# A change to a kernel

A Trainium2 kernel in raw Bass. Each change is traced through the code before it is run; then its result is given, and at the end why.

## The inputs

From the reference program:

~~~python
D_MODEL = 1024
BATCH = 1
SEQ = 512
DEPTH = 1
DEC_BATCH = 8
DEC_SEQ = 4
PAST_LEN = 2048
PAGE_SIZE = 128
HEAD_DIM = 64
D_ATT = D_MODEL
N_ATT_HEADS = D_ATT // HEAD_DIM
D_SSM = D_MODEL
N_SSM_HEADS = D_SSM // HEAD_DIM
N_SSM_GROUPS = 2
D_STATE = 128
CONV_WIDTH = 4
CONV_DIM = D_SSM + 2 * N_SSM_GROUPS * D_STATE
SSD_CHUNK = 128
D_MIX = D_ATT + D_SSM
DILATED_CONFIGS = ((128, 1), (512, 4), (2048, 16))
MAX_WINDOW = 2048
ATT_BLOCK = 128
PEER_HEADS = 8
PEER_NKEYS = 128
PEER_EXPERTS = PEER_NKEYS * PEER_NKEYS
PEER_TOPK = 16
PEER_DKEY = 256
PEER_BLOCK = 128
LN_EPS = 1e-5
RMS_EPS = 1e-5
ALPHA = (2 * DEPTH) ** 0.25
BETA = (8 * DEPTH) ** -0.25
Q_OFF = 0
K_OFF = D_ATT
V_OFF = 2 * D_ATT
Z_OFF = 3 * D_ATT
XBC_OFF = Z_OFF + D_SSM
DT_OFF = XBC_OFF + CONV_DIM
N_IN = DT_OFF + N_SSM_HEADS
kernel_name = 'hybrid_ssd_dilated_peer_step'
~~~

The reference program's inputs, by name, type and shape:

~~~text
x_prompt: float32 [1, 512, 1024]
x_sample: float32 [8, 4, 1024]
cache_k: float32 [1, 8, 2048, 16, 64]
cache_v: float32 [1, 8, 2048, 16, 64]
state_conv: float32 [1, 8, 3, 1536]
state_ssm: float32 [1, 8, 16, 64, 128]
w_in: float32 [1, 1024, 5648]
conv_w: float32 [1, 1536, 4]
conv_b: float32 [1, 1536]
dt_bias: float32 [1, 16]
a_log: float32 [1, 16]
d_skip: float32 [1, 16]
ssm_norm_g: float32 [1, 1024]
w_out: float32 [1, 2048, 1024]
ln1_g: float32 [1, 1024]
ln1_b: float32 [1, 1024]
peer_wq: float32 [1, 1024, 2048]
peer_keys: float32 [1, 2, 128, 128]
peer_u: float32 [1, 16384, 1024]
peer_v: float32 [1, 16384, 1024]
ln2_g: float32 [1, 1024]
ln2_b: float32 [1, 1024]
~~~

## The kernel

This version passes the check below. Parts that the changes do not touch are left out, as marked.

~~~python
import math
from contextlib import ExitStack
import numpy as np
import concourse.bass as bass
from concourse import mybir
F32 = mybir.dt.float32
U32 = mybir.dt.uint32
F32R = mybir.dt.float32r
I32 = mybir.dt.int32
ALU = mybir.AluOpType
ACT = mybir.ActivationFunctionType
AX = mybir.AxisListType
P = 128
D = 1024
# ... lines 15 to 20 left out
TILES = QT + 1
# ... lines 22 to 32 left out
PH, PK, TOPK = 8, 128, 16
SLOTS = PH * TOPK
# ... lines 35 to 37 left out
SLAB = 32
GRP = 4
DT = 3
DEN = DT * P
FOLD = P // NS
RING = 8
SLOTS_S = SLOTS // FOLD
# ... lines 45 to 61 left out
def constants():
# ... lines 63 to 86 left out
    at, parts = {}, []
    n = 0
    for name, a in cols.items():
        at[name] = (n, a.shape[1])
# ... lines 91 to 93 left out
CONST_AT, CONST_TABLE, PROMPT_BIAS, SAMPLE_BIAS = constants()
# ... lines 95 to 97 left out
        self.sem, self.base, self.n = sem, 0, 0
# ... lines 99 to 102 left out
    def wait(self, eng):
        eng.wait_ge(self.sem, self.base + self.n)
    def enter(self, i, per):
        self.outer, self.per = self.base + self.n, per
# ... lines 107 to 110 left out
def layer(nc, t):
    ctx = ExitStack()
    with ctx:
        def sem(name):
            return ctx.enter_context(nc.semaphore(name))
# ... lines 116 to 131 left out
        def cut(at, *dims):
            n = int(np.prod(dims))
            assert at * KW + n <= 206 * KW, (at, dims)
            return shaped(arena[:, int(at * KW):int(at * KW) + n], dims)
# ... lines 136 to 140 left out
        def const(name):
            at, w = CONST_AT[name]
# ... lines 143 to 184 left out
        bank = ctx.enter_context(nc.psum_tensor("bank", [P, 8, 512], F32))
# ... lines 186 to 209 left out
        def copy_cache(sp, side, x):
# ... lines 211 to 213 left out
            sp.dma_start(cutout(t[dst], 0), cutout(t[src], NT * D)).then_inc(copied, 16)
# ... lines 215 to 233 left out
        def act_project(act):
            for c in range(DC):
                act.wait_ge(x_in[c // 4], 16)
                act.copy(xs[0][:, c, 0:TOK], xraw[:, c]).then_inc(x_hi, 1)
            act.wait_ge(dtw_in, 32)
            act.copy(dtw[0], dtw_raw).then_inc(x_hi, 1)
            def hi(x, s, free):
                act.wait_ge(w_raw[s], x * 16 + 16)
                act.wait_ge(*free)
                act.copy(ws[0][:, s], wraw[:, s]).then_inc(w_hi, 1)
# ... lines 244 to 255 left out
        def pool_project(pool):
# ... lines 257 to 259 left out
            for k in range(2):
                pool.tensor_copy(xs[k][:, :, TOK:], nothing.unsqueeze(1).to_broadcast([P, DC, TPAD - TOK])).then_inc(x_pad, 1)
            pool.memset(xbc[:, :, 0:3], 0.0).then_inc(zeroed, 1)
            pool.memset(dt, 0.0).then_inc(zeroed, 1)
            with pool.Fori(0, BLOCKS // 4) as x:
                for s in range(4):
                    pool.wait_ge(w_hi, x * 4 + (s + 1))
                    pool.tensor_tensor(ws[1][:, s], wraw[:, s], ws[0][:, s].bitcast(F32), ALU.subtract).then_inc(w_lo, 1)
        def dve_split_x(dve):
            for c in range(DC):
                dve.wait_ge(x_hi, c + 1)
                dve.tensor_tensor(xs[1][:, c, 0:TOK], xraw[:, c], xs[0][:, c, 0:TOK].bitcast(F32), ALU.subtract).then_inc(x_lo, 1)
            dve.wait_ge(x_hi, DC + 1)
            dve.tensor_tensor(dtw[1], dtw_raw, dtw[0].bitcast(F32), ALU.subtract).then_inc(x_lo, 1)
# ... lines 274 to 303 left out
        def dve_project(dve):
# ... lines 305 to 321 left out
            with dve.Fori(0, VG // 2) as x:
                for n in range(2 * TILES):
                    s, i = n // TILES, n % TILES
                    dve.wait_ge(rows_ready, x * 10 + (n + 1))
                    dve.tensor_copy(vz[0:rows(i), i, bass.ds(x * 512 + s * 256, 256)], bank[0:rows(i), 4 + n % 2, 0:2 * P]).then_inc(rows_kept, 1)
        after = {}
# ... lines 328 to 353 left out
        def act_dt(act):
            act.wait_ge(dve_chain.sem, after["abs"])
            act.activation(tmpa, tmpa, ACT.Exp, scale=-1.0).then_inc(dt_made, 1)
            act.activation(negA, alog, ACT.Exp).then_inc(dt_made, 1)
            act.wait_ge(dve_chain.sem, after["ratio"])
# ... lines 359 to 386 left out
        def silu(act, f):
            act.wait_ge(dve_chain.sem, f * (2 * CW) + (after["conv0"] + 2 * CW))
            n = silu_slot[0] % 3 % 2
            silu_slot[0] += 1
            act.activation(xc[:, bass.ds(f, 1)].rearrange("p o n -> p (o n)"), ctmp[:, n], ACT.Silu).then_inc(silu_done, 1)
        silu_slot = [0]
        def sp_states(sp):
            sp.wait_ge(feat_kept, FT + 2)
            store(sp, t["o_kT"], qk[:, 8:16])
            sp.wait_ge(dve_chain.sem, after["ext"])
# ... lines 397 to 400 left out
            sp.dma_start(t["o_vs"], vz[0:NS, QT, 0:D]).then_inc(vs_stored, 16)
# ... lines 402 to 417 left out
        def pool_stage(pool):
            pool.wait_ge(rows_ready, VG * TILES)
            def pair(p, s):
                for dst, lo in ((qst, 0), (kst, 8)):
                    pool.tensor_copy(dst[:, s], qk[:, bass.ds(p + lo, 1), 0:SEQ].rearrange("p o n -> p (o n)")).then_inc(staged, 1)
# ... lines 423 to 429 left out
        def pe_attend(pe):
# ... lines 431 to 434 left out
            pe.wait_ge(dve_chain.sem, after["dA"])
            def scores(n, s, r, i, u):
# ... lines 437 to 442 left out
            def turn(n, s, r, i, u):
                pe.wait_ge(exp_done, u + 3)
                pe.wait_ge(pt_kept, u + 1)
                for kt in range(i + 1):
                    mm = pe.transpose(bank[:, 2 + n % 2, kt * P:(kt + 1) * P], pst[:, n % 2, kt * P:(kt + 1) * P], ident)
                mm.then_inc(turned, 1)
            def values(n, s, r, i, u):
# ... lines 450 to 472 left out
        def dve_attend(dve):
            dve.sem_inc(s_free, 2)
            dve.sem_inc(att_kept, 2)
            def bias(n, s, r, i, u):
# ... lines 477 to 481 left out
                dve.scalar_tensor_tensor(sst[:, n % 2, 0:k], bank[:, n % 2, 0:k], E ** -0.5, bst[:, r, SEQ - k:SEQ],
                                         ALU.mult, ALU.add).then_inc(s_free, 1)
                dve.wait_ge(s_free, u + 3)
                dve.tensor_reduce(nmax[:, n % 4:n % 4 + 1], sst[:, n % 2, 0:k], AX.X, ALU.max, negate=True).then_inc(max_ready, 1)
            def norm(n, s, r, i, u):
# ... lines 487 to 490 left out
                dve.tensor_scalar(att[:, i, bass.ds(pp * (4 * E) + (2 * s + r) * E, E)], bank[:, 4 + n % 2, 0:E],
                                  rden[:, n % 4:n % 4 + 1], None, ALU.mult).then_inc(att_kept, 1)
# ... lines 493 to 501 left out
        def act_attend(act):
            act.sem_inc(exp_done, 2)
            act.sem_inc(pt_kept, 2)
            def exp(n, s, r, i, u):
# ... lines 506 to 508 left out
                act.activation(pst[:, n % 2, 0:k], sst[:, n % 2, 0:k], ACT.Exp, bias=nmax[:, n % 4:n % 4 + 1],
                               accum_out=den[:, n % 4:n % 4 + 1]).then_inc(exp_done, 1)
            def keep(n, s, r, i, u):
# ... lines 512 to 514 left out
                act.copy(ptst[:, n % 2, 0:k], bank[:, 2 + n % 2, 0:k]).then_inc(pt_kept, 1)
# ... lines 516 to 522 left out
            for n in range(2 * QT):
                i, c0 = n // 2, 4 * (n % 2)
                act.wait_ge(attT_ready, n + 1)
                act.copy(mixT[:, c0:c0 + 4, i * P:(i + 1) * P], bank[:, 6 + n % 2, :].rearrange("p (c n) -> p c n", c=4)).then_inc(attT_kept, 1)
# ... lines 527 to 534 left out
        def sp_samples(sp):
            sp.wait_ge(rows_kept, VG * TILES + 2)
            sp.wait_ge(silu_done, XF + 1)
            def keys_of(b0, first):
                for h in range(2):
                    if not first:
                        sp.wait_ge(k_used, b0 * 2 + (h + 3))
                    sp.dma_start(kring[:, h], t["cache_kT"][bass.ds(b0, 1), h].rearrange("b p c n -> p (b c) n")).then_inc(k_in[h], 16)
# ... lines 543 to 558 left out
        def dve_samples(dve):
# ... lines 560 to 564 left out
            def place_q(s, b):
                dve.wait_ge(k_used, b * 2 + 2)
                for r in range(2):
                    dve.tensor_copy(by_chunk(qflat[s][E * r:E * r + E], r),
                                    qk[E * r:E * r + E, 0:DC, bass.ds(b * NT + SEQ, NT)].rearrange("p (g c) n -> p g c n", g=2)).then_inc(qd_ready, 1)
            def soft(b):
# ... lines 571 to 574 left out
                dve.scalar_tensor_tensor(sdec[:, KEYS:KALL], bank[:, 2, 0:NT], E ** -0.5, sbias[:, KEYS:KALL],
                                         ALU.mult, ALU.add).then_inc(d_biased, 1)
# ... lines 577 to 581 left out
                dve.tensor_scalar(sdec, sdec, rden[:, 0:1], None, ALU.mult).then_inc(d_scaled, 1)
# ... lines 583 to 591 left out
            def between(b, s, more=True):
                soft(b)
                if more:
                    place_q(s, b + 2)
                keep(b - 1)
                rows_out(b)
# ... lines 598 to 611 left out
        def act_samples(act):
            act.sem_inc(d_kept, 1)
            def exp(b):
                act.wait_ge(d_max, b + 1)
                act.activation(sdec, sdec, ACT.Exp, bias=nmax[:, 0:1], accum_out=den[:, 0:1]).then_inc(d_exp, 1)
            def keep(b):
# ... lines 618 to 620 left out
                act.copy(ptnew[0:NT], bank[0:NT, 5, 3 * P:4 * P]).then_inc(d_kept, 1)
            act.wait_ge(ks_turned, 1)
            act.copy(ksam.rearrange("p (b n) -> p b n", b=2), bank[0:NS, 6:8, :]).then_inc(ks_kept, 1)
            def values_of(b0, first):
                for n, (lo, hi, dst) in enumerate(((0, 3, vring[:, 0:3]), (3, 6, vring[:, 3:6]), (6, 7, vring2))):
                    if not first:
                        act.wait_ge(v_used, b0 * KB + (hi - KB))
                    act.dma_start(dst, t["cache_v"][bass.ds(b0, 1), lo:hi].rearrange("b k p n -> p (b k) n")).then_inc(v_in[n], 16)
                if not first:
                    act.wait_ge(d_pv, b0 + 1)
                act.dma_start(vnew[0:NT], t["o_vs"][bass.ds(b0 * NT, NT)]).then_inc(vnew_in, 16)
# ... lines 632 to 643 left out
        def pe_samples(pe):
# ... lines 645 to 648 left out
            def scores(b, s):
# ... lines 650 to 662 left out
            def tail(b, s):
                pe.wait_ge(d_scaled, b + 1)
                pe.wait_ge(d_kept, b + 1)
                for kb in range(KB):
                    turn = pe.matmul if kb % 4 == 0 else pe.transpose
# ... lines 668 to 714 left out
            def wait(self, eng, i, name):
                eng.wait_ge(self.sem, self.counts[i, name])
# ... lines 717 to 767 left out
        def pool_ssd_run(pool):
            pool.wait_ge(d_out, 3 + 2 * NB)
            pool.wait_ge(dve_chain.sem, after["dA"])
# ... lines 771 to 789 left out
        def pe_ssd_run(pe):
            pe.wait_ge(d_out, 3 + 2 * NB)
            pe.wait_ge(silu_done, XF + 1)
            for i in range(TILES):
# ... lines 794 to 825 left out
                if i == 0:
                    pe.wait_ge(dve_chain.sem, after["dA"])
# ... lines 828 to 876 left out
        def act_ssd_run(act):
            act.wait_ge(d_out, 3 + 2 * NB)
            for i in range(TILES):
# ... lines 880 to 914 left out
                for g in range(GR):
                    act_ssd.count_done(i, f"sq{g}", act.activation(yu[0:r, g * 512:(g + 1) * 512], yb[0:r, g * 512:(g + 1) * 512], ACT.Square,
                                                               accum_out=ssq[0:r, g:g + 1]))
# ... lines 918 to 922 left out
        def dve_ssd_run(dve):
            dve.wait_ge(normg_in, 16)
            dve.wait_ge(consts_in, 96)
            for i in range(TILES):
# ... lines 927 to 962 left out
                else:
                    for b in seqs:
# ... lines 965 to 971 left out
                        dve_ssd.count_done(i, f"hn{b}", dve.tensor_tensor(by_head(hn[:, b % 2], P), by_head(hn[:, b % 2], P), two_banks(4, P), ALU.add))
# ... lines 973 to 975 left out
                dve_ssd.count_done(i, "t_inter", dve.tensor_tensor(by_head(yb, r), two_banks(0, r), per_head(eacs[0:r], r), ALU.mult))
                dve_ssd.wait(dve, i, "t_inter")
                pe_ssd.wait(dve, i, "y3")
                dve_ssd.count_done(i, "y_add", dve.tensor_tensor(by_head(yb, r), by_head(yb, r), two_banks(6, r), ALU.add))
                if i:
                    act_ssd.wait(dve, i - 1, "sq1")
                dve_ssd.count_done(i, "xD", dve.tensor_tensor(by_head(yu, r), by_head(xtok, r), per_head(dskip[0:r], r), ALU.mult))
                dve_ssd.wait(dve, i, "xD")
                dve_ssd.count_done(i, "y_full", dve.tensor_tensor(yb[0:r], yb[0:r], yu[0:r], ALU.add))
                dve_ssd.wait(dve, i, "y_full")
                act_ssd.wait(dve, i, "zsilu")
                dve_ssd.count_done(i, "u", dve.tensor_tensor(yb[0:r], yb[0:r], zs[0:r], ALU.mult))
                act_ssd.wait(dve, i, "sq1")
                dve_ssd.count_done(i, "var", dve.tensor_scalar(rstd[0:r], ssq[0:r], 1.0 / 512, EPS, ALU.mult, ALU.add))
# ... lines 990 to 994 left out
                for g in range(GR):
                    c = slice(g * 512, (g + 1) * 512)
                    dve_ssd.count_done(i, f"n{g}", dve.scalar_tensor_tensor(yo[0:r, c], yb[0:r, c], rstd[0:r, g:g + 1], normg[0:r, c], ALU.mult, ALU.mult))
# ... lines 998 to 1000 left out
        wout = cut(10, 16, D)
        h1 = cut(186, TILES, D)
        hh = overlay(169, DC, TOK, kind=F32R), overlay(142, DC, TOK, kind=F32R)
        xres, lng, lnb, hpre = cut(118, 2, D), cut(126, D), cut(130, D), cut(134, 2, D)
# ... lines 1005 to 1010 left out
        def layer_norm(dve, n, i, dst, work, g, b, product, loaded):
            r, s, step = rows(i), n % 2, ln_step
            x, residual = work[0:r, s], loaded()
            step(dve.scalar_tensor_tensor(x.rearrange("p (b n) -> p b n", b=2), residual.rearrange("p (b n) -> p b n", b=2), ALPHA,
                                          product, ALU.mult, ALU.add))
# ... lines 1016 to 1022 left out
            step(dve.tensor_scalar(mv[0:r, s, 1:2], mv[0:r, s, 1:2], EPS, None, ALU.add))
# ... lines 1024 to 1027 left out
            step(dve.tensor_scalar(x, x, mv[0:r, s, 0:1], mv[0:r, s, 1:2], ALU.subtract, ALU.mult))
            step.wait(dve)
            step(dve.tensor_tensor(x, x, g[0:r], ALU.mult))
            step.wait(dve)
            step(dve.tensor_tensor(dst, x, b[0:r], ALU.add))
# ... lines 1033 to 1062 left out
        def turn_h(pe, i):
# ... lines 1064 to 1066 left out
            for c in range(DC):
                mm = pe.transpose(bank[:, 4 + c // 4, (c % 4) * P:(c % 4) * P + rows(i)], h1[0:rows(i), i, c * P:(c + 1) * P],
# ... lines 1069 to 1073 left out
        def low_h(dve, i):
            for k in range(2):
                dve.wait_ge(h_hi, 2 * i + k + 1)
                hi, lo = (x[:, 4 * k:4 * k + 4, i * P:i * P + rows(i)] for x in hh)
                dve.tensor_tensor(lo, turned_h(i, k), hi.bitcast(F32), ALU.subtract).then_inc(h_lo, 1)
        def dve_out(dve):
            dve.wait_ge(ln_in, 32)
            act_ssd.wait(dve, QT, "last_kept")
            for i in range(TILES):
# ... lines 1083 to 1086 left out
                layer_norm(dve, i, i, h1[0:rows(i), i], hpre, lng, lnb, bank[0:rows(i), 2 * (i % 2):2 * (i % 2) + 2, :], loaded)
# ... lines 1088 to 1090 left out
        def act_out(act):
            for i in range(TILES):
                act_root(act, i, i)
                for k in range(2):
                    act.wait_ge(h_turned, 2 * i + k + 1)
                    act.copy(hh[0][:, 4 * k:4 * k + 4, i * P:i * P + rows(i)], turned_h(i, k)).then_inc(h_hi, 1)
            act.wait_ge(ln_step.sem, lnm["out", QT])
            for g in range(1, FOLD):
                act.dma_start(h1[g * NS:(g + 1) * NS, QT], h1[0:NS, QT]).then_inc(h_folded, 16)
        h_folded = sem("h_folded")
        QF = 2 * PH
        qT, skT = cut(66, 2, TOK), cut(74, 2, P)
        uraw = [overlay(at, DC, P) for at in (75, 79, 159, 163)]
        us = overlay(84, 4, DC, P, kind=F32R), overlay(50, 4, DC, P, kind=F32R)
        u_in, u_hi, u_lo = [sem(f"u_in{s}") for s in range(4)], sem("u_hi"), sem("u_lo")
        sall = cut(10, TILES, QF, PK)
        skT_in = sem("skT_in")
        q_ready, q_kept, s_ready, s_kept = (sem(n) for n in ("q_ready", "q_kept", "s_ready", "s_kept"))
        sall_zeroed = sem("sall_zeroed")
        def sp_query(sp):
# ... lines 1111 to 1115 left out
            with sp.Fori(1, QF // 4) as k:
                for s in range(4):
                    sp.wait_ge(u_lo, k * 4 + (s - 3))
                    sp.dma_start(uraw[s], t["peer_wq"][bass.ds(k * 4 + s, 1)].rearrange("f p c n -> p (f c) n")).then_inc(u_in[s], 16)
        def hi_of(act, s, q):
            act.wait_ge(u_in[s], q * 16 + 16)
            act.copy(us[0][:, s], uraw[s]).then_inc(u_hi, 1)
        def pool_query(pool):
            pool.wait_ge(mixed, TILES)
            pool.memset(sall[:, QT], 0.0).then_inc(sall_zeroed, 1)
# ... lines 1126 to 1134 stand in the diff
            pe.wait_ge(h_lo, 2 * TILES)
            pe.wait_ge(skT_in, 16)
            pe.wait_ge(ln_step.sem, lnm["out", QT])
            pe.sem_inc(s_ready, 2)
            def query(f, s):
                pe.wait_ge(u_lo, f + 1)
                pe.wait_ge(q_kept, f + 1)
# ... lines 1142 to 1146 left out
            def score(f, s):
                pe.wait_ge(q_kept, f + 3)
                pe.wait_ge(s_kept, f * 2 + 2)
# ... lines 1150 to 1153 left out
            with pe.Fori(0, QF // 4) as k:
# ... lines 1155 to 1159 left out
        def act_query(act):
# ... lines 1161 to 1164 left out
            with act.Fori(0, QF // 4) as k:
                for s in range(4):
# ... lines 1167 to 1169 left out
                    act.copy(qT[:, s % 2].rearrange("p (h n) -> p h n", h=2), bank[:, 2 * (s % 2):2 * (s % 2) + 2, 0:HALF]).then_inc(q_kept, 1)
                    hi_of(act, s, k + 1)
        def dve_query(dve):
            dve.sem_inc(s_kept, 4)
            dve.wait_ge(sall_zeroed, 1)
            with dve.Fori(0, QF // 4) as k:
                for s in range(4):
                    f = k * 4 + s
                    dve.wait_ge(s_ready, f + 3)
                    dve.tensor_copy(sall[:, 0:QT, bass.ds(f, 1)].rearrange("p i o n -> p i (o n)"),
                                    bank[:, 4 + 2 * (s % 2), :].rearrange("p (i n) -> p i n", n=P)).then_inc(s_kept, 1)
                    dve.tensor_copy(sall[0:NS, QT, bass.ds(f, 1)].rearrange("p o n -> p (o n)"), bank[0:NS, 5 + 2 * (s % 2), 0:P]).then_inc(s_kept, 1)
        K8 = 8
# ... lines 1183 to 1192 stand in the diff
        slotT = cut(133, 3, DEN)
# ... lines 1194 to 1202 stand in the diff
            step = topk
            dve.wait_ge(s_kept, 2 * QF + 4)
            NEGBIG = -3.0e38
            fences = []
            def fence():
# ... lines 1208 to 1244 stand in the diff
                if kept is not None:
                    dve.wait_ge(ch_turned, kept)
                iv = si.rearrange("p (h s) k -> p h s k", s=2)
                for side in range(2):
                    step(dve.tensor_tensor(hot, caf[:, side].unsqueeze(3).to_broadcast([P, PH, TOPK, TOPK]),
                                           const("iota")[:, 0:TOPK].unsqueeze(1).unsqueeze(1).to_broadcast([P, PH, TOPK, TOPK]), ALU.is_equal))
                    step.wait(dve)
                    step(dve.tensor_tensor(hot, hot, iv[:, :, side].unsqueeze(2).to_broadcast([P, PH, TOPK, TOPK]), ALU.mult))
                    step.wait(dve)
                    step(dve.tensor_reduce(chosen[:, side].rearrange("p (h k) -> p h k", k=TOPK), hot, AX.X, ALU.add))
                    step.wait(dve)
                dve.wait_ge(gate_exp, exps)
                step(dve.tensor_reduce(hsum, cv2, AX.X, ALU.add))
                step.wait(dve)
                step(dve.reciprocal(hrec, hsum))
                step.wait(dve)
                step(dve.tensor_tensor(chosen[:, 2].rearrange("p (h k) -> p h k", k=TOPK), cv2,
                                       hrec.unsqueeze(2).to_broadcast([P, PH, TOPK]), ALU.mult))
                step.wait(dve)
                return shifted
            for s, (i, r, to, gates) in enumerate(((DT, P, rows3, gate3), (QT, NS, rows4, gate4))):
                shifted = tile(sall[:, i], s + 1, None)
                if s == 0:
                    after["shifted_sparse"] = shifted
                step(dve.scalar_tensor_tensor(to[0:r], chosen[0:r, 0], float(PK), chosen[0:r, 1], ALU.mult, ALU.add))
# ... lines 1270 to 1278 stand in the diff
        EARLY, SLABS = AHEAD * TILES, DEN // SLAB
        assert EARLY + SLABS * GRP == PK
        LEAD = 3
        slab = [cut(10, PK, SLAB), cut(26, PK, SLAB)]
        aring = cut(66, 4, DEN)
        hot_a, hot_b = cut(100, 2, 4, P), cut(104, 2, 4, P)
        gring = [cut(108 + 4 * r, D) for r in range(6)] + [cut(42, D), cut(46, D)]
# ... lines 1286 to 1290 left out
        folded = sem("folded")
        row_in = [sem(f"row_in{r}") for r in range(RING)]
        row_done = sem("row_done")
        GS = SLAB // 4
        GROUPS = PK // GRP
        UROWS = SLOTS + SLOTS_S
        def pool_gather(pool):
# ... lines 1298 to 1306 stand in the diff
                pool.indirect_dma_start(gring[g % RING], None, table, bass.IndirectOffsetOnAxis(ap=at, axis=0)).then_inc(row_in[g % RING], 16)
        def sp_up(sp):
            for s in range(4):
                sp.sem_inc(a_stored[s], 16)
            for s in range(2):
                sp.sem_inc(slab_stored[s], 16)
            def fetch(a, s, free):
                sp.wait_ge(*free)
                sp.dma_start(uraw[s], t["peer_u"][bass.ds(a, 1)].rearrange("a p c n -> p (a c) n")).then_inc(u_in[s], 16)
            def keep(a, s, g):
                sp.wait_ge(gelu_done, a + 5)
                sp.dma_start(t["act"][bass.ds(g, 1), :, s].rearrange("g p n -> p (g n)"), aring[:, s]).then_inc(a_stored[s], 16)
            for s in range(4):
                fetch(s, s, (u_lo, s + (QF - 3)))
            with sp.Fori(0, EARLY // 4) as x:
                for s in range(4):
                    fetch(x * 4 + (s + 4), s, (u_lo, x * 4 + (s + QF + 1)))
                    keep(x * 4 + s, s, x)
            def keep_slab(n, s):
                sp.wait_ge(g_kept, n * GS + (GS + 2))
                sp.dma_start(t["gate"][bass.ds(n, 1)].rearrange("s p a n -> p (s a) n"), slab[s]).then_inc(slab_stored[s], 16)
            def last_rows(n, first=False, more=True):
                for s in range(4):
                    if more:
                        a = n * 4 + (EARLY + s + 4)
                        fetch(a, s, (u_lo, QF + EARLY + s + 1) if first and s < LEAD else (u_lo2, n * 4 + (s + 1 - LEAD)))
                    keep(n * 4 + (EARLY + s), s, n + EARLY // 4)
# ... lines 1334 to 1340 left out
            sp.wait_ge(slab_stored[0], 16 * (1 + SLABS // 2))
            for k in range(GRP):
                sp_rows(sp, 0, 0, k)
            sp.wait_ge(hot_ready, DEN // 4)
            for s in range(4):
                sp.wait_ge(a_stored[s], 32)
            sp_gelus(sp, 0, 0)
# ... lines 1348 to 1353 stand in the diff
            def gelu(a, s, q):
                act.wait_ge(u_done, a + 1)
                act.wait_ge(a_stored[s], q * 16 + 16)
                act.activation(aring[:, s], bank[:, s, 0:DEN], ACT.Gelu).then_inc(gelu_done, 1)
            def block(i, shifted):
                for n in range(AHEAD):
                    a, q = i * AHEAD + n, i * (AHEAD // 4) + n // 4
                    gelu(a, n % 4, q)
                    hi_of(act, n % 4, q + (QF // 4 + 1))
                    if n == AHEAD - 3:
                        act.wait_ge(topk.sem, shifted)
                        act.activation(cv2, cv2, ACT.Exp).then_inc(gate_exp, 1)
            with act.Fori(0, 2) as i:
                block(i, i * SPARSE_TILE + after["shifted_sparse"])
            with act.Fori(0, DT) as i:
                block(i + 2, i * PER_TILE + after["shifted"])
                act.wait_ge(ch_turned, i + 2)
                act.copy(slotT[:, :, bass.ds(i * P, P)], bank[:, 6, 0:3 * P].rearrange("p (j n) -> p j n", j=3)).then_inc(ch_kept, 1)
            act.wait_ge(topk.sem, after["sparse"])
# ... lines 1373 to 1375 left out
            def last_rows(n, sl, more=True):
                for s in range(4):
                    a, q = n * 4 + (EARLY + s), n + EARLY // 4
                    gelu(a, s, q)
                    if more:
                        hi_of(act, s, q + (QF // 4 + 1))
                    for par in range(2):
                        act.wait_ge(g_done, n * GS + (2 * s + par + 3))
                        act.copy(slab[sl][:, :, 8 * s + 4 * par:8 * s + 4 * par + 4].rearrange("p a n -> p n a"),
# ... lines 1385 to 1392 left out
        def pe_up(pe):
            pe.sem_inc(ch_turned, 1)
            pe.sem_inc(g_done, 2)
            pe.wait_ge(q_kept, QF + 2)
            pe.wait_ge(s_kept, 2 * QF + 4)
# ... lines 1398 to 1403 left out
            with pe.Fori(0, 2 * AHEAD // 4) as x:
                for s in range(4):
                    up(x * 4 + s, s, (u_lo, x * 4 + (s + QF + 1)))
            with pe.Fori(0, DT) as i:
                for n in range(AHEAD):
                    a = i * AHEAD + (2 * AHEAD + n)
                    up(a, n % 4, (u_lo, a + (QF + 1)))
                pe.wait_ge(topk.sem, i * PER_TILE + (after["sparse"] + PER_TILE))
# ... lines 1412 to 1415 left out
            pe.wait_ge(ch_kept, DT + 1)
            def slab_rows(n, first=False):
                for s in range(4):
                    low = (u_lo, QF + EARLY + s + 1) if first and s < LEAD else (u_lo2, n * 4 + (s + 1 - LEAD))
                    up(n * 4 + (EARLY + s), s, low)
# ... lines 1421 to 1430 left out
        def dot(dve, r, turn, h, w, j):
            dve.wait_ge(row_in[r], turn * 16 + 16)
            dve.scalar_tensor_tensor(gring[r], gring[r], 1.0, h, ALU.mult, ALU.mult, accum_out=w[:, bass.ds(j, 1)]).then_inc(row_done, 1)
        def weighted_row(dve, r, turn, acc, w, j, g):
            dve.wait_ge(row_in[r], turn * 16 + 16)
            dve.wait_ge(row_done, g)
            dve.scalar_tensor_tensor(acc, gring[r], w[:, bass.ds(j, 1)], acc, ALU.mult, ALU.add).then_inc(row_done, 1)
        SLAB_ROWS = SLABS * 4
        def dve_onehots(dve):
            dve.sem_inc(weighted, 8)
            dve.sem_inc(v_lo, 4)
            dve.wait_ge(ch_kept, DT + 1)
            def quarter(x, n2, s, last):
                m = x * 8 + (4 * n2 + s)
                for par in range(2):
                    w = x * (2 * GS) + (n2 * GS + 2 * s + par)
                    dve.wait_ge(g_done, w + 1)
                    for j in range(4):
                        at = lambda row: slotT[:, row, bass.ds(w * 4 + j, 1)]
                        dve.tensor_scalar(hot_a[:, par, j], const("iota"), at(0), None, ALU.is_equal)
                        mm = dve.tensor_scalar(hot_b[:, par, j], const("iota"), at(1), at(2), ALU.is_equal, ALU.mult)
                    mm.then_inc(hot_ready, 1)
                if not (last and 4 * n2 + s + LEAD >= 8):
# ... lines 1454 to 1460 stand in the diff
                        quarter(x, n2, s, False)
            for n2 in range(2):
# ... lines 1463 to 1469 stand in the diff
        vraw, vs = overlay(10, 4, D), (overlay(152, 8, D, kind=F32R), overlay(75, 8, D, kind=F32R))
        prod = [overlay(184, DEN), overlay(140, DEN)]
        acc3, accS = cut(38, D), cut(148, D)
        a_in, gate_in = [sem(f"a_in{s}") for s in range(2)], [sem(f"gate_in{s}") for s in range(2)]
        vraw_in = [sem(f"vraw_in{s}") for s in range(4)]
# ... lines 1475 to 1482 stand in the diff
            sp.dma_start(vraw[:, k], t["peer_v"][bass.ds(a, 1)].rearrange("a p n -> p (a n)")).then_inc(vraw_in[k], 16)
        def sp_gelus(sp, x, par):
            g = x * 2 + par
            sp.wait_ge(weighted, g * GRP + 4)
            sp.dma_start(agrp[par], t["act"][bass.ds(g, 1)].rearrange("g p k n -> p (g k) n")).then_inc(a_in[par], 16)
        def sp_gates(sp, x, par):
            g = x * 2 + par
            sp.dma_start(ggrp[par].rearrange("p (s a n) -> p s (a n)", a=GRP, n=SLAB),
                         t["gate"].rearrange("s p a n -> p s (a n)")[:, :, bass.ds(g * (GRP * SLAB), GRP * SLAB)])\
                .then_inc(gate_in[par], 16)
        def sp_values(sp):
# ... lines 1494 to 1497 left out
            sp.wait_ge(u_done, PK)
# ... lines 1499 to 1505 left out
            with sp.Fori(1, PAIRS) as x:
# ... lines 1507 to 1509 left out
        def act_values(act):
            for s in range(4):
                act.wait_ge(a_stored[s], 16 * (GROUPS + 1))
            def pair(x):
                for j in range(8):
                    par, k = j // GRP, j % GRP
                    act.wait_ge(vp_done, x * 8 + (j + 1))
                    act.wait_ge(vraw_in[k], x * 32 + (16 * par + 16))
                    act.copy(vs[0][:, j], vraw[:, k]).then_inc(v_hi, 1)
                    act.wait_ge(weighted, x * 8 + (j + 9))
# ... lines 1520 to 1530 stand in the diff
        def pe_values(pe):
            pe.sem_inc(vp_done, 8)
            pe.wait_ge(gelu_done, PK + 4)
            pe.wait_ge(g_kept, SLABS * GS + 2)
            def pair(x, first=False, last=False):
                for j in range(8):
                    pe.wait_ge(ga_lo, x * 8 + (j + 3))
                    pe.wait_ge(v_lo, x * 8 + (j + 5))
                    for i in range(DT):
                        for half in range(2):
                            mm = product(pe, bank[:, 2 * i + half, :], [w[:, j, i * P:(i + 1) * P] for w in ga],
                                         [v[:, j, half * 512:(half + 1) * 512] for v in vs], first and j == 0, last and j == 7)
                    mm.then_inc(vp_done, 1)
            pair(0, first=True)
            with pe.Fori(1, PAIRS - 1) as x:
                pair(x)
            pair(PAIRS - 1, last=True)
        def dve_values(dve):
# ... lines 1549 to 1551 left out
            dve.wait_ge(u_done, PK)
# ... lines 1553 to 1557 left out
            def pair(x, row):
                for j in range(8):
                    par, k = j // GRP, j % GRP
                    a = x * 8 + j
                    if k == 0:
                        dve.wait_ge(a_in[par], x * 16 + 16)
                        dve.wait_ge(gate_in[par], x * 16 + 16)
                    dve.wait_ge(ga_lo, a + 1)
                    dve.tensor_tensor(prod[j % 2].rearrange("p (s n) -> p s n", n=SLAB),
                                      agrp[par][:, k].rearrange("p (s n) -> p s n", n=SLAB),
                                      ggrp[par].rearrange("p (s a n) -> p s a n", a=GRP, n=SLAB)[:, :, k], ALU.mult).then_inc(weighted, 1)
                    dve.wait_ge(v_hi, a + 1)
                    dve.tensor_tensor(vs[1][:, j], vraw[:, k], vs[0][:, j].bitcast(F32), ALU.subtract).then_inc(v_lo, 1)
                    row(x, 2 * j)
                    dve.wait_ge(ga_hi, a + 1)
                    dve.tensor_tensor(ga[1][:, j], prod[j % 2], ga[0][:, j].bitcast(F32), ALU.subtract).then_inc(ga_lo, 1)
                    row(x, 2 * j + 1)
            done = SLAB_ROWS + 2 * RING
            turn = lambda x, i: x * 2 + (done // RING + i // RING)
            def gate_rows(n, w, gates):
                dve.wait_ge(w_gelu, n)
# ... lines 1579 to 1585 stand in the diff
            dve.wait_ge(acc_zeroed, 2)
            gate_rows(1, w3, gate3)
            with dve.Fori(US_PAIRS, V3_PAIRS) as x:
# ... lines 1589 to 1602 stand in the diff
                sp.wait_ge(ln_step.sem, lnm["out", TILES + n])
                s = (TILES + n) % 2
                sp.dma_start(t["o_y"][i * P:i * P + rows(i)], yres[0:rows(i), s]).then_inc(y_stored[s], 16)
# ... lines 1606 to 1612 stand in the diff
        def dve_final(dve):
            dve.wait_ge(ln2_in, 32)
# ... lines 1615 to 1621 stand in the diff
                        dve.wait_ge(vp_done, PK + 8)
                    if n >= 2:
                        dve.wait_ge(y_stored[(TILES + n) % 2], 16 * (n // 2))
                    return h1[0:rows(i), i]
                s = (TILES + n) % 2
                if i == DT:
                    found = acc3.rearrange("p (b n) -> p b n", b=2)
# ... lines 1629 to 1696 left out
def lay_out(a):
    f = {k: np.asarray(v) for k, v in a.items()}
    tok = np.concatenate([f["x_prompt"].reshape(SEQ, D), f["x_sample"].reshape(NS, D)], 0)
    w = f["w_in"][0]
    blocks = lambda m: m.reshape(DC, P, m.shape[1] // P, P).transpose(2, 1, 0, 3)
    qkv_z = np.concatenate([w[:, 4 * D:4 * D + XF * P], w[:, 0:2 * D], w[:, 2 * D:4 * D]], 1)
    across = lambda v: np.broadcast_to(v[None, :], (P, v.shape[0]))
    perseq = lambda m, n: m.transpose(2, 0, 1).reshape(n, P, -1).transpose(1, 0, 2)
    ins = {
# ... lines 1706 to 1716 left out
        "cache_v": f["cache_v"][0][:, sample_positions()].reshape(NB, KB, P, D),
        "ssm_norm_g": across(f["ssm_norm_g"][0]),
        "state_ssm": f["state_ssm"][0].transpose(0, 3, 1, 2).reshape(NB, N, D),
        "w_out": f["w_out"][0].reshape(16, P, D).transpose(1, 0, 2),
        "ln1_g": across(f["ln1_g"][0]), "ln1_b": across(f["ln1_b"][0]),
        "peer_wq": blocks(f["peer_wq"][0]), "peer_keys": f["peer_keys"][0].transpose(2, 0, 1),
        "peer_u": f["peer_u"][0].reshape(PK, PK, DC, P).transpose(0, 3, 2, 1),
        "peer_v": f["peer_v"][0].reshape(PK, PK, D),
        "peer_rows": f["peer_u"][0],
        "ln2_g": across(f["ln2_g"][0]), "ln2_b": across(f["ln2_b"][0]),
        "cache_k": f["cache_k"][0].reshape(NB, WIN, D), "cache_vall": f["cache_v"][0].reshape(NB, WIN, D),
    }
    return {k: np.ascontiguousarray(v) for k, v in ins.items()}
OUTS = {
    "o_kT": (P, 8, TOK), "o_conv": (P, XF, 3), "o_ext": (P, XF, NB * 7), "o_v": (SEQ, D), "o_vs": (NS, D),
    "o_hp": (N, D), "o_hs": (NB, N, D),
    "o_ks": (NB, WIN, D), "o_vsall": (NB, WIN, D), "o_y": (TOK, D),
}
def kernel(**inputs):
# ... lines 1736 to 1739 left out
    t = {k: nc.dram_tensor(k, v.shape, F32, kind="ExternalInput").ap() for k, v in ins.items()}
    t.update({k: nc.dram_tensor(k, s, F32, kind="ExternalOutput").ap() for k, s in OUTS.items()})
    t["gate"] = nc.dram_tensor("gate", (DEN // SLAB, P, PK, SLAB), F32, kind="Internal").ap()
    t["act"] = nc.dram_tensor("act", (PK // GRP, P, GRP, DEN), F32, kind="Internal").ap()
# ... lines 1744 to 1754 left out
    return (y[:SEQ].reshape(1, SEQ, D), y[SEQ:].reshape(NB, NT, D), k_prompt, v_prompt, conv_prompt, h_prompt,
            r["o_ks"].reshape(1, NB, WIN, H, E), r["o_vsall"].reshape(1, NB, WIN, H, E), conv_sample, h_sample)
~~~

## The check

Each version is built for the chip and then run in the instruction-level simulator with its race detector on. The run must end, and the outputs must be finite and agree with the reference within bounds. A version can fail by a data race, a semaphore race, a deadlock, NaN or inf, wrong values, a read of memory that it has not written, or a refusal by the build. The simulator fills memory that was never written with NaN and refuses most reads of bytes that still belong to an earlier tile.

## Change 1, to the kernel above

~~~diff
--- before.py
+++ after.py
@@ -1126,9 +1126,16 @@
             def lo(a, s):
                 pool.wait_ge(u_hi, a + 1)
                 pool.tensor_tensor(us[1][:, s], uraw[s], us[0][:, s].bitcast(F32), ALU.subtract).then_inc(u_lo, 1)
-            with pool.Fori(0, (QF + EARLY) // 4) as x:
+            with pool.Fori(0, (QF + 2 * AHEAD) // 4) as x:
                 for s in range(4):
                     lo(x * 4 + s, s)
+            pool.wait_ge(topk.sem, after["sparse"])
+            for g in range(EARLY_ROWS):
+                lo(QF + 2 * AHEAD + g, g % 4)
+                if g >= 4:
+                    pool.wait_ge(erow_done, g - 3)
+                pool.indirect_dma_start(ering[g % 4], None, t["peer_rows"], bass.IndirectOffsetOnAxis(ap=rows3[:, g:g + 1], axis=0))\
+                    .then_inc(erow_in[g % 4], 16)
             for s in range(LEAD):
                 lo(QF + EARLY + s, s)
         def pe_query(pe):
@@ -1183,10 +1190,13 @@
         sc, sv = cut(100, QF, PK), cut(108, QF, TOPK)
         su = cut(109, QF, TOPK).bitcast(U32)
         si = cut(110, QF, TOPK)
-        cand = cut(111, PH, TOPK, TOPK)
+        FULL = TOPK // 2
+        CAND = TOPK + (FULL - 1) * FULL + TOPK - FULL
+        cand = cut(111, PH, CAND)
         cv, cu, ca = cut(119, PH, TOPK), cut(119.5, PH, TOPK).bitcast(U32), cut(120, PH, TOPK).bitcast(U32)
         caf = cut(120.5, 2, PH, TOPK)
         cb_ = cut(121.5, PH, TOPK).bitcast(U32)
+        first_, last_, row_ = cut(114, PH, TOPK), cut(114.5, PH, TOPK), cut(115, PH, TOPK)
         hot = cut(122, PH, TOPK, TOPK)
         chosen = cut(130, 3, PH * TOPK)
         hsum, hrec = cut(131.5, PH), cut(131.6, PH)
@@ -1194,9 +1204,12 @@
         rows3, w3, gate3 = cut(138, SLOTS).bitcast(U32), cut(139, SLOTS), cut(138.5, SLOTS)
         rows4, gate4 = cut(140, SLOTS).bitcast(U32), cut(140.5, SLOTS)
         rowsS, gateS, wS = cut(139.5, SLOTS_S).bitcast(U32), cut(139.625, SLOTS_S), cut(139.75, SLOTS_S)
+        EARLY_ROWS = DT * TOPK
+        ering = [cut(34 + 4 * r, D) for r in range(4)]
+        erow_in, erow_done, h_copied = [sem(f"erow_in{s}") for s in range(4)], sem("erow_done"), sem("h_copied")
         picked, gate_exp, ch_turned, ch_kept = sem("picked"), sem("gate_exp"), sem("ch_turned"), sem("ch_kept")
         topk = Steps(sem("topk"))
-        PER_TILE = 1 + 5 * QF + 2 + 5 * PH + 5 + 2 * 3 + 3
+        PER_TILE = 1 + 5 * QF + 4 + 5 * PH + 11 + 2 * 3 + 3
         SPARSE_TILE = PER_TILE + 2
         cv2 = cut(132, PH, TOPK)
         def dve_topk(dve):
@@ -1208,37 +1221,57 @@
                 step.wait(dve)
                 fences.append(0)
                 dve.memset(small(900 + len(fences), 1), 0.0)
-            def top16(values, width, out_v, out_i, n):
+            def top16(values, width, out_v, out_i, n, row=None):
+                done = 0
+                def between(f):
+                    nonlocal done
+                    if row and f % 4 == 3 and done < TOPK:
+                        row(done)
+                        done += 1
                 for k in range(2):
                     fence()
                     for f in range(n):
                         step(dve.max(out_v(f, k), values(f)))
+                        between(f)
                     fence()
                     for f in range(n):
                         step(dve.max_index(out_i(f, k), out_v(f, k), values(f)))
+                        between(f)
                     if k == 0:
                         fence()
                         for f in range(n):
                             step(dve.match_replace(values(f), out_v(f, k), values(f), NEGBIG))
-            def tile(scores, exps, kept):
+                            between(f)
+            def tile(scores, exps, kept, row=None):
                 step(dve.tensor_copy(sc, scores))
                 step.wait(dve)
-                top16(lambda f: sc[:, f], PK, lambda f, k: sv[:, f, K8 * k:K8 * k + K8], lambda f, k: su[:, f, K8 * k:K8 * k + K8], QF)
+                top16(lambda f: sc[:, f], PK, lambda f, k: sv[:, f, K8 * k:K8 * k + K8], lambda f, k: su[:, f, K8 * k:K8 * k + K8], QF, row)
                 step.wait(dve)
                 step(dve.tensor_copy(si, su))
                 v = sv.rearrange("p (h s) k -> p h s k", s=2)
-                step(dve.tensor_tensor(cand, v[:, :, 0].unsqueeze(3).to_broadcast([P, PH, TOPK, TOPK]),
-                                       v[:, :, 1].unsqueeze(2).to_broadcast([P, PH, TOPK, TOPK]), ALU.add))
+                spread = lambda x, n: x.unsqueeze(3).to_broadcast([P, PH, x.shape[2], n])
+                step(dve.tensor_tensor(cand[:, :, 0:TOPK], v[:, :, 0, 0:1].to_broadcast([P, PH, TOPK]), v[:, :, 1], ALU.add))
+                step(dve.tensor_tensor(cand[:, :, TOPK:CAND - FULL].rearrange("p h (a b) -> p h a b", b=FULL), spread(v[:, :, 0, 1:FULL], FULL),
+                                       v[:, :, 1, 0:FULL].unsqueeze(2).to_broadcast([P, PH, FULL - 1, FULL]), ALU.add))
+                step(dve.tensor_tensor(cand[:, :, CAND - FULL:], v[:, :, 0, FULL:], v[:, :, 1, 0:1].to_broadcast([P, PH, FULL]), ALU.add))
                 step.wait(dve)
-                flat = cand.rearrange("p h a b -> p h (a b)")
-                top16(lambda f: flat[:, f], TOPK * TOPK, lambda f, k: cv[:, f, K8 * k:K8 * k + K8],
+                top16(lambda f: cand[:, f], CAND, lambda f, k: cv[:, f, K8 * k:K8 * k + K8],
                       lambda f, k: cu[:, f, K8 * k:K8 * k + K8], PH)
                 step.wait(dve)
-                step(dve.tensor_scalar(ca, cu, 4, None, ALU.logical_shift_right))
-                step(dve.tensor_scalar(cb_, cu, 15, None, ALU.bitwise_and))
+                step(dve.tensor_scalar(ca, cu, 3, None, ALU.logical_shift_right))
+                step(dve.tensor_scalar(cb_, cu, 7, None, ALU.bitwise_and))
                 step.wait(dve)
                 step(dve.tensor_copy(caf[:, 0], ca))
                 step(dve.tensor_copy(caf[:, 1], cb_))
+                step.wait(dve)
+                step(dve.scalar_tensor_tensor(last_, caf[:, 0], float(FULL + 1), caf[:, 1], ALU.is_equal, ALU.mult))
+                step(dve.tensor_scalar(first_, caf[:, 0], 1.0, float(FULL), ALU.is_equal, ALU.mult))
+                step(dve.tensor_scalar(row_, caf[:, 0], -1.0, 0.0, ALU.add, ALU.max))
+                step.wait(dve)
+                step(dve.tensor_tensor(caf[:, 0], row_, last_, ALU.add))
+                step(dve.tensor_tensor(first_, first_, last_, ALU.subtract))
+                step.wait(dve)
+                step(dve.tensor_tensor(caf[:, 1], caf[:, 1], first_, ALU.add))
                 step(dve.tensor_tensor(cv2, cv, cv[:, :, 0:1].to_broadcast([P, PH, TOPK]), ALU.subtract))
                 shifted = step.n
                 step.wait(dve)
@@ -1270,9 +1303,14 @@
                 step(dve.tensor_copy(gates[0:r], chosen[0:r, 2]))
                 step.wait(dve)
             after["sparse"] = step.base + step.n
+            dve.wait_ge(h_copied, 1)
             with dve.Fori(0, DT) as i:
                 step.enter(i, PER_TILE)
-                after["shifted"] = step.outer + tile(sall[:, bass.ds(i, 1)].rearrange("p o f n -> p (o f) n"), i + 3, i + 1)
+                def early_dot(r):
+                    at = ering[r % 4].rearrange("p (b n) -> p b n", b=2)
+                    dve.wait_ge(erow_in[r % 4], i * (16 * TOPK // 4) + 16 * (r // 4 + 1))
+                    dve.scalar_tensor_tensor(at, at, 1.0, bank[:, 4:6, :], ALU.mult, ALU.mult, accum_out=w3[:, bass.ds(i * TOPK + r, 1)]).then_inc(erow_done, 1)
+                after["shifted"] = step.outer + tile(sall[:, bass.ds(i, 1)].rearrange("p o f n -> p (o f) n"), i + 3, i + 1, early_dot)
             step.leave(DT)
             after["topk"] = after["sparse"] + DT * PER_TILE
         AHEAD = 16
@@ -1298,9 +1336,10 @@
             pool.wait_ge(topk.sem, after["topk"])
             pool.wait_ge(ch_turned, DT + 1)
             pool.wait_ge(folded, 16 * 2 * FOLD)
+            pool.wait_ge(erow_done, EARLY_ROWS)
             tables = (t["peer_rows"], t["peer_v"].rearrange("a p n -> (a p) n"))
-            for g in range(2 * UROWS):
-                table, j = tables[g // UROWS], g % UROWS
+            for g in range(2 * UROWS - EARLY_ROWS):
+                table, j = tables[(g + EARLY_ROWS) // UROWS], (g + EARLY_ROWS) % UROWS
                 at = rows3[:, j:j + 1] if j < SLOTS else rowsS[:, j - SLOTS:j - SLOTS + 1]
                 if g >= RING:
                     pool.wait_ge(row_done, g - RING + 1)
@@ -1348,6 +1387,8 @@
             keep_slab(SLABS - 1, 1)
         def act_up(act):
             act.wait_ge(s_ready, QF + 2)
+            act.wait_ge(s_kept, 2 * QF + 4)
+            act.copy(bank[:, 4:6, :], h1[:, DT].rearrange("p (b n) -> p b n", b=2)).then_inc(h_copied, 1)
             act.sem_inc(ch_kept, 1)
             act.sem_inc(gelu_done, 4)
             act.sem_inc(g_kept, 2)
@@ -1454,7 +1495,7 @@
                     u = (s + LEAD) % 4
                     dve.wait_ge(u_hi, m + (QF + EARLY + LEAD + 1))
                     dve.tensor_tensor(us[1][:, u], uraw[u], us[0][:, u].bitcast(F32), ALU.subtract).then_inc(u_lo2, 1)
-                dot(dve, 4 * n2 + s, x, h1[:, DT], w3, m)
+                dot(dve, 4 * n2 + s, x, h1[:, DT], w3, m + EARLY_ROWS)
             with dve.Fori(0, SLABS // 2 - 1) as x:
                 for n2 in range(2):
                     for s in range(4):
@@ -1463,7 +1504,7 @@
                 for s in range(4):
                     quarter(SLABS // 2 - 1, n2, s, True)
             for g in range(SLAB_ROWS, SLAB_ROWS + 2 * RING):
-                dot(dve, g % RING, g // RING, h1[:, DT], w3, g)
+                dot(dve, g % RING, g // RING, h1[:, DT], w3, g + EARLY_ROWS)
         ga = overlay(50, 8, DEN, kind=F32R), overlay(62, 8, DEN, kind=F32R)
         agrp = [cut(at, GRP, DEN) for at in (132, 142)]
         ggrp = [cut(at, GRP * DEN) for at in (26, 32)]
@@ -1475,8 +1516,9 @@
         v_hi, v_lo, ga_hi, ga_lo, weighted, vp_done = (sem(n) for n in ("v_hi", "v_lo", "ga_hi", "ga_lo", "weighted", "vp_done"))
         w_gelu, w_ready, acc_zeroed = sem("w_gelu"), sem("w_ready"), sem("acc_zeroed")
         PAIRS = GROUPS // 2
-        U3_PAIRS, US_PAIRS, V3_PAIRS = 4, 6, 14
-        assert SLAB_ROWS + 2 * RING + 16 * U3_PAIRS == SLOTS and 16 * (V3_PAIRS - US_PAIRS) == SLOTS
+        U3_PAIRS, US_PAIRS, V3_PAIRS, VS_PAIRS = 1, 3, 11, 13
+        ROWS3 = SLOTS - EARLY_ROWS
+        assert SLAB_ROWS + 2 * RING + 16 * U3_PAIRS == ROWS3 and 16 * (V3_PAIRS - US_PAIRS) == SLOTS
         def sp_rows(sp, x, par, k):
             a = x * 8 + (par * GRP + k)
             sp.wait_ge(v_lo, a + 1)
@@ -1520,11 +1562,11 @@
                     act.copy(ga[0][:, j], prod[j % 2]).then_inc(ga_hi, 1)
             with act.Fori(0, U3_PAIRS + 1) as x:
                 pair(x)
-            act.wait_ge(row_done, SLOTS)
+            act.wait_ge(row_done, ROWS3)
             act.activation(w3, w3, ACT.Gelu).then_inc(w_gelu, 1)
             with act.Fori(U3_PAIRS + 1, US_PAIRS + 1) as x:
                 pair(x)
-            act.wait_ge(row_done, UROWS)
+            act.wait_ge(row_done, UROWS - EARLY_ROWS)
             act.activation(wS, wS, ACT.Gelu).then_inc(w_gelu, 1)
             with act.Fori(US_PAIRS + 1, PAIRS) as x:
                 pair(x)
@@ -1579,7 +1621,7 @@
                 dve.tensor_tensor(w, w, gates, ALU.mult).then_inc(w_ready, 1)
                 dve.wait_ge(w_ready, n)
             with dve.Fori(0, U3_PAIRS) as x:
-                pair(x, lambda x, i: dot(dve, i % RING, turn(x, i), h1[:, DT], w3, x * 16 + (done + i)))
+                pair(x, lambda x, i: dot(dve, i % RING, turn(x, i), h1[:, DT], w3, x * 16 + (done + i + EARLY_ROWS)))
             dve.wait_ge(h_folded, 16 * (FOLD - 1))
             with dve.Fori(U3_PAIRS, US_PAIRS) as x:
                 pair(x, lambda x, i: dot(dve, i % RING, turn(x, i), h1[:, QT], wS, x * 16 + (i - 16 * U3_PAIRS)))
@@ -1589,14 +1631,16 @@
                 pair(x, lambda x, i: weighted_row(dve, i % RING, turn(x, i), acc3, w3, x * 16 + (i - 16 * US_PAIRS), x * 16 + (done + i)))
             dve.wait_ge(folded, 16 * 2 * FOLD)
             gate_rows(2, wS, gateS)
-            with dve.Fori(V3_PAIRS, PAIRS) as x:
+            with dve.Fori(V3_PAIRS, VS_PAIRS) as x:
                 pair(x, lambda x, i: weighted_row(dve, i % RING, turn(x, i), accS, wS, x * 16 + (i - 16 * V3_PAIRS), x * 16 + (done + i)))
+            with dve.Fori(VS_PAIRS, PAIRS) as x:
+                pair(x, lambda x, i: None)
         ln2_in, y_stored = sem("ln2_in"), [sem(f"y_stored{s}") for s in range(2)]
         unfolded = sem("unfolded")
         lng2, lnb2, hpre2, yres = cut(108, D), cut(112, D), cut(116, 2, D), cut(124, 2, D)
         LAST = (DT, QT, 0, 1, 2)
         def sp_final(sp):
-            sp.wait_ge(row_done, 2 * UROWS)
+            sp.wait_ge(row_done, 2 * UROWS - EARLY_ROWS)
             sp.dma_start(lng2, t["ln2_g"]).then_inc(ln2_in, 16)
             sp.dma_start(lnb2, t["ln2_b"]).then_inc(ln2_in, 16)
             for n, i in enumerate(LAST):
@@ -1606,7 +1650,7 @@
             sp.wait_ge(y_stored[1], 48)
             sp.wait_ge(y_stored[0], 32)
         def pe_final(pe):
-            pe.wait_ge(row_done, 2 * UROWS)
+            pe.wait_ge(row_done, 2 * UROWS - EARLY_ROWS)
             for half in range(2):
                 mm = pe.matmul(bank[0:NS, 6 + half, :], const("fold"), accS[:, half * 512:(half + 1) * 512], start=True, stop=True)
             mm.then_inc(unfolded, 1)
@@ -1615,7 +1659,7 @@
             for n, i in enumerate(LAST):
                 def loaded(n=n, i=i):
                     if i == DT:
-                        dve.wait_ge(row_done, 2 * UROWS)
+                        dve.wait_ge(row_done, 2 * UROWS - EARLY_ROWS)
                     elif i == QT:
                         dve.wait_ge(unfolded, 1)
                     else:
~~~

### Trace

1. The hunks, in order:
- `pool_query`: the loop shrinks to `(QF + 2 * AHEAD) // 4`. A wait on `topk.sem` follows, then 48 `lo` plus gathers into `ering`; touches `erow_in`, `erow_done`, `rows3`.
- Buffers: `cand` becomes [PH, CAND]; `first_`, `last_`, `row_` appear at 114 to 115.5.
- `ering` at 34 to 50, six semaphores, new `PER_TILE`.
- `top16` and `tile`: interleaved rows, three candidate adds, new decode.
- The DVE tile loop: `h_copied` wait and `early_dot` (banks 4, 5, `w3`).
- `pool_gather`: an `erow_done` wait, index shift by 48, fewer trips.
- `act_up`: `s_kept` wait and copy of `h1[:, DT]` into banks 4, 5.
- Dots shifted by `EARLY_ROWS`; pair constants; `row_done` totals in ACT, SP, PE, DVE.

2. Block counts on Pool. QF = 16 and AHEAD = 16, so the loop covers indices 0..47. The new loop covers 48..95, which equals QF + EARLY = 96. Index 48 is a multiple of 4, so slot `g % 4` agrees with the block's slot. The three LEAD blocks 96..98 follow as before.

3. Can Pool's wait for `after["sparse"]` deadlock? The sparse tiles need `gate_exp` 2, issued by ACT in block 1 at n = 13, after `gelu(29)`. That needs `u_done` 30 and hence `u_lo` 46. Pool has delivered 48 by then, so the wait is met.

4. Do the gathers deadlock with the tiles? Dots 0..15 run inside tile 0's first `top16`, before its `gate_exp` wait. Gather 15 follows `lo(63)`, whose `u_hi` comes from ACT's `hi_of` at a = 43 (index a + QF + 4), block 2, n = 11, ahead of the wait for `shifted` at n = 13. `gelu(43)` needs `u_lo` 60, that is g = 11, which needs the wait before gather 10, `erow_done` 7, to pass. That count comes from dots 0..6. Tile 1 needs gather 31, `lo(79)`, a = 59, block 3, n = 11. Block 3 begins after `ch_turned` 2, which PE gives after tile 0 completes. Tile 1's dots need nothing later. Tile 2 repeats this with `lo(95)` at a = 75, block 4, n = 11. No cycle.

5. Ring arithmetic. `between` fires at f = 3, 7, 11, 15 in five loops, 20 chances cut to 16 by `done < TOPK`. `early_dot` waits `erow_in[r % 4]` at i*64 + 16*(r//4+1): r = 0 of tile 0 wants 16, r = 5 of tile 1 wants 96, r = 15 of tile 2 wants 192. Each slot gets 4 gathers per tile, 12*16 = 192 in all. Gather g waits `erow_done` g - 3, the dot of row g - 4. Only one gather per slot semaphore is in flight, which respects the Trainium skill's DMA page on shared semaphores.

6. Does `ering` overlap live scores? `sall = cut(10, TILES, QF, PK)` is 5*16*128 words, 40 KiB, 10 to 50. Tile DT sits at 34..42 and QT at 42..50. Both are consumed in the sparse pass, and Pool waits for `after["sparse"]`. The loop reads tiles 0..2, at 10..34. `us[1]` starts at 50. Later, `gring` at 42 and 46 is behind `pool.wait_ge(erow_done, EARLY_ROWS)`. `slab[1]` at 26..42 is written only after one-hots, which DVE issues after all its dots. The rings are disjoint in time.

7. `rows3` is written in the sparse pass at s = 0 before the awaited count. `w3` at 139..139.5 lies clear of `slotT` (133..137.5), `gate3` and `rowsS`.

8. Banks 4 and 5. Are the query scores still being read when ACT writes? `act.wait_ge(s_kept, 2 * QF + 4)` covers every DVE copy, hence every PE score. ACT writes 4-byte data, and DVE waits `h_copied`. `early_dot` has one PSUM input, `bank[:, 4:6, :]`, and one SBUF input, which the Trainium skill's PSUM page permits. Gelus read banks 0..3 and the turn uses bank 6. The final `pe.wait_ge(topk.sem, ...)` at i = 2 covers all tiles before slab products. The bodies of `up` and the slab matmul are not printed. `h1[:, DT]` was settled by `act_out`'s wait on `ln_step`.

9. Candidate set. A sum in the top 16 has (a+1)(b+1) <= 16. Row 0 takes 16 columns, rows 1..7 take 8, rows 8..15 take column 0; row 1 needs b <= 7 and row 8 needs b = 0, so nothing needed is lost. CAND = 16 + 56 + 8 = 80. `cand` is 640 words, 2.5 KiB, ending at 113.5, below `first_` at 114.

10. Decode, A = c >> 3, B = c & 7. c = 11: A = 1, B = 3, row 0, b = 3 + 8 = 11. c = 21: A = 2, B = 5, row 1, b = 5. c = 71: A = 8, row 7, b = 7. c = 76: A = 9, B = 4, row 8 + 4 = 12, b = 4 - 4 = 0. All right. Each in-place update has a `step.wait` after its readers, and the final `step.wait` precedes `hot`.

11. Steps: 1 + 80 + (1 + 3) + 40 + (2 + 2 + 3 + 2 + 1 + 1 = 11) + 6 + 3, equal to the new `PER_TILE`. `early_dot` increments only `erow_done`, so `topk` stays exact.

12. Later rows. SLOTS_S = 32, UROWS = 160, gathers 320 - 48 = 272. DVE consumes 48 in slabs, 16 after, 16 in pair 0, 32 in pairs 1..2, 128 in 3..10, 32 in 11..12: 272. Gather g and dot column both use g + 48. `turn` begins at 64 // 8 = 8, matching the local ring. The V phase starts at g = 112, where (112 + 48) // 160 = 1 and j = 0.

13. ACT waits `row_done` 80 after pairs 0 and 1; DVE reaches 80 in pair 0. It waits 112 after pair 3; DVE reaches that in pair 2. `gate_rows(1)` and `gate_rows(2)` precede pairs 3 and 11, so both gelus can be reached.

14. Pairs 13..15 carry no rows. Do they lose a wait? `prod` reuse is held by `ga_lo` and `ga_hi`, which stay. `sp_final` and `pe_final` follow their value loops in queue order and wait 272; PE's banks 6, 7 are apart from 0..5. `acc3` and `accS` are complete at 272.

15. Names: Pool reads `after["sparse"]` while being built. `pool_gather` already reads `after["topk"]`, set later in the same DVE function. The block order itself is not printed, nor is the total of semaphores.

16. No fault was found. The riskiest new access is the gather into `ering` over `sall`, closed by `pool.wait_ge(topk.sem, after["sparse"])`. The next is the ACT write to banks 4 and 5, closed by its `s_kept` wait. The forecast is a pass, with a remainder for the unprinted lines and for how strictly the race detector orders the early dots.

Verdict before the run: it passes the check (chance of passing: 82 in 100).

### Result

The version passed the check. It also gave the right result on a Trainium2 chip.

## Why change 1 passed

A near version deadlocked:

~~~text
DeadlockException: Deadlock detected!
simulate(): machine quiescent with 6 timeline(s) still parked — deadlock:
  Core 0: DVE waits for ACT, ACT waits for PE, PE waits for PL, PL waits for DVE.
  The program has branches, so an instruction said to be still to come may never run.
  Core 0: DVE is stuck at I-2358 (TensorReduce, kernel.py:1281): gate_exp (Sem203) is 2 and must be >= 3. ACT I-6226 (Activation, kernel.py:1397) would add 1, but comes 39 instructions after I-6137, where ACT is stuck.
[cut]
~~~

From that version to this one (the hunks that bear on the fault; one other is left out):

~~~diff
--- before.py
+++ after.py
@@ -1222,20 +1222,29 @@
                 fences.append(0)
                 dve.memset(small(900 + len(fences), 1), 0.0)
-            def top16(values, width, out_v, out_i, n):
+            def top16(values, width, out_v, out_i, n, row=None):
+                done = 0
+                def between(f):
+                    nonlocal done
+                    if row and f % 4 == 3 and done < TOPK:
+                        row(done)
+                        done += 1
                 for k in range(2):
                     fence()
                     for f in range(n):
                         step(dve.max(out_v(f, k), values(f)))
+                        between(f)
                     fence()
                     for f in range(n):
                         step(dve.max_index(out_i(f, k), out_v(f, k), values(f)))
+                        between(f)
                     if k == 0:
                         fence()
                         for f in range(n):
                             step(dve.match_replace(values(f), out_v(f, k), values(f), NEGBIG))
-            def tile(scores, exps, kept):
+                            between(f)
+            def tile(scores, exps, kept, row=None):
                 step(dve.tensor_copy(sc, scores))
                 step.wait(dve)
-                top16(lambda f: sc[:, f], PK, lambda f, k: sv[:, f, K8 * k:K8 * k + K8], lambda f, k: su[:, f, K8 * k:K8 * k + K8], QF)
+                top16(lambda f: sc[:, f], PK, lambda f, k: sv[:, f, K8 * k:K8 * k + K8], lambda f, k: su[:, f, K8 * k:K8 * k + K8], QF, row)
                 step.wait(dve)
                 step(dve.tensor_copy(si, su))
~~~

The riskiest place is a cycle over four engines. In `tile`, DVE waits `dve.wait_ge(gate_exp, exps)`, with `exps` 3 for the first looped tile. ACT issues that `Exp` only at n = 13 of block 2, after `gelu(45)`. That needs `u_lo` 62, so Pool must pass `lo(61)` (g = 13), and the gather before it waits `erow_done` 9. The dots must therefore come before the `gate_exp` wait. Passing `early_dot` as `row` does this: `between` fires in the first `top16`, which has 20 openings for 16 dots, and none of the dots' own inputs needs a later result of that tile.

In the near version `tile` and `top16` had no `row` argument, so no dot could run inside them. Its call site is not printed, but the message fits dots issued after `tile(...)` returned. The message has DVE stuck at I-2358, a TensorReduce, with `gate_exp` 2 and 3 wanted, and the ring DVE, ACT, PE, Pool. Pool's semaphore is not printed. By the code it likely stops after `lo(52)`, at `erow_done` 1. PE then lacks `u_lo` 54 for `up(37)`, and ACT lacks that product for `gelu(37)`, short of the `Exp`. The rule comes from the code: a consumer that frees a ring slot must not stand behind a wait whose increment depends on work that the ring's producer does only after it has waited for that slot.

The trace in hindsight. The forecast was right. Step 4 decided it, placing dots 0..15 in the first `top16`, ahead of the `gate_exp` wait, and following Pool, PE and ACT round. It counted to `gelu(43)` for gather 15; the `Exp` itself follows `gelu(45)`, which asks for `erow_done` 9, also met. The closing step ranked the `ering` overlap over `sall` as riskiest, while the near run shows the order of the dots was the tight place. The pass settles step 15's doubts on block order and semaphore total, and, for this run, the slab product bodies left out in step 8.

To carry over. When a gather ring is put into a producer's stream that also feeds other engines, check that the ring's consumer runs before any wait whose increment depends on that producer's later work, counting to the exact instruction that increments.
